# A change to a kernel

A Trainium2 kernel in Tile for eight cores. Each change is traced through the code before it is run; then its result is given, and at the end why.

## The inputs

From the reference program:

~~~python
D_MODEL = 1024
BATCH = 1
SEQ = 512
DEPTH = 1
SSM_HEADS = 16
SSM_HEAD_DIM = 64
SSM_D_INNER = SSM_HEADS * SSM_HEAD_DIM
SSM_GROUPS = 2
SSM_STATE = 128
SSM_CONV_DIM = SSM_D_INNER + 2 * SSM_GROUPS * SSM_STATE
GDN_HEADS = 8
GDN_HEAD_K = 128
GDN_HEAD_V = 128
GDN_K_DIM = GDN_HEADS * GDN_HEAD_K
GDN_V_DIM = GDN_HEADS * GDN_HEAD_V
GDN_QKV_DIM = 2 * GDN_K_DIM + GDN_V_DIM
CONV_K = 4
CHUNK = 64
FFN_HIDDEN = -(-8 * D_MODEL // (3 * 256)) * 256
EPS = 1e-6
IN_SPLIT_SIZES = (SSM_D_INNER, SSM_CONV_DIM, SSM_HEADS,
                  GDN_QKV_DIM, GDN_V_DIM, GDN_HEADS, GDN_HEADS,
                  D_MODEL, D_MODEL)
IN_DIM = sum(IN_SPLIT_SIZES)
IN_SPLIT_IDX = tuple(int(i) for i in np.cumsum(IN_SPLIT_SIZES)[:-1])
kernel_name = "hybrid_ssd_gdn_gated_merge_block"
_first_inputs = setup_float32
_narrow_inputs = setup_float32
~~~

The reference program's inputs, by name, type and shape, before any split over the cores:

~~~text
x: bfloat16 [1, 512, 1024]
norm_mix_w: bfloat16 [1, 1024]
w_in: bfloat16 [1, 1024, 8736]
ssm_conv_w: bfloat16 [1, 4, 1536]
ssm_conv_b: bfloat16 [1, 1536]
ssm_dt_bias: bfloat16 [1, 16]
ssm_a_log: bfloat16 [1, 16]
ssm_d: bfloat16 [1, 16]
ssm_norm_w: bfloat16 [1, 1024]
gdn_conv_w: bfloat16 [1, 4, 3072]
gdn_a_log: bfloat16 [1, 8]
gdn_dt_bias: bfloat16 [1, 8]
gdn_norm_w: bfloat16 [1, 128]
w_proj_ssm: bfloat16 [1, 1024, 1024]
w_proj_gdn: bfloat16 [1, 1024, 1024]
w_out: bfloat16 [1, 1024, 1024]
norm_ffn_w: bfloat16 [1, 1024]
w_ffn_in: bfloat16 [1, 1024, 5632]
w_ffn_down: bfloat16 [1, 2816, 1024]
final_norm_w: bfloat16 [1024]
~~~

## The kernel

This version passes the check below. Parts that the changes do not touch are left out, as marked.

~~~python
from concourse import mybir, bass
from concourse.alu_op_type import AluOpType as A
from concourse.replica_groups import PhysicalAddress, get_dma_mask_from_physical, logical_to_physical_core_id
F = mybir.ActivationFunctionType
BF = mybir.dt.bfloat16
F32 = mybir.dt.float32
SYNC = mybir.DependencyInfo(mybir.DependencyClass.Sync, mybir.DependencyReason.DATA)
NOSYNC = mybir.DependencyInfo(mybir.DependencyClass.NoSync, mybir.DependencyReason.SCHED_ONLY)
C_ZS, C_XS, C_B, C_C, C_DT = 0, 1024, 2048, 2304, 2560
C_Q, C_K, C_V = 2576, 3600, 4624
C_ZG, C_A, C_BETA = 5648, 6672, 6680
C_GS, C_GG = 6688, 7712
EPS = 1e-6
def input_shard_spec():
    ax = ("core_a", "core_b", "hbm")
    return {
        "ssm_dt_bias": (None, ax),
        "ssm_a_log": (None, ax),
        "ssm_d": (None, ax),
        "gdn_a_log": (None, ax),
        "gdn_dt_bias": (None, ax),
    }
def kernel(tc, ins, outs):
    nc = tc.nc
    V, S, PE, G = nc.vector, nc.scalar, nc.tensor, nc.gpsimd
# ... lines 26 to 28 left out
    def nosync(after, before):
        tc.add_manual_dep(after.ins, before.ins.name, NOSYNC, reason="act table phase")
    with tc.sbuf_pool(name="sb", bufs=1) as sb, tc.psum_pool(name="ps", bufs=1) as ps:
        _n = [0]
        def T(shape, dt=BF, name=None, tag=None, bufs=1):
            _n[0] += 1
            if tag:
                return sb.tile(shape, dt, name=name or f"t{_n[0]}", tag=tag, bufs=bufs)
            return sb.tile(shape, dt, name=name or f"t{_n[0]}")
        def TB(shape, dt=BF, name=None):
            return T(shape, dt, name, tag="two_k", bufs=24)
        def TT(shape=(128, 512), dt=BF):
            return T(list(shape), dt, tag="tmp", bufs=5)
        def P(tag, shape, dt=F32, bufs=2):
            _n[0] += 1
            return ps.tile(shape, dt, name=f"p{_n[0]}", tag=tag, bufs=bufs)
# ... lines 45 to 50 left out
        HS = [128, 128, 96]
        actR = [T([HS[t], 8, 64], name=f"actR{t}") for t in range(3)]
        bcx = nc.dram_tensor("bcx", [8, 64, 512], BF, kind="Internal").ap()
        shared = [bcx] + [t[:] for t in (gsR, ggR, ysR, ygR, x2t, rall, *actR)]
        with tc.collective(replica_groups=[list(range(8))], shared_outs=shared, sems=15) as cc:
            def a2a(dst, src, sem):
                inc = cc.remote_dma_broadcast_einops(dst[:], src[:], remote_sem=cc.sems[sem], rearrange="R p S f -> S p R f")
                cc.wait_inc(cc.sems[sem], inc, acquire=[dst[:]])
            def ag(dst, src, sem, pat):
                inc = cc.remote_dma_broadcast_einops(dst[:], src[:], remote_sem=cc.sems[sem], repeat=pat)
                cc.wait_inc(cc.sems[sem], inc, acquire=[dst[:]])
# ... lines 62 to 85 left out
            def wload(nm, off):
                w[nm] = TB([128, 8, 128], name="w_" + nm)
                nc.sync.dma_start(out=w[nm][:], in_=win[:, :, bass.ds(off, 128)])
# ... lines 89 to 125 left out
            def bload(**kw):
                d = nc.sync.dma_start(**kw)
                if len(bulk) >= 4:
                    tc.add_manual_dep(d.ins, bulk[-4].ins.name, SYNC, reason="bound the queue ahead of the exchanges")
                bulk.append(d)
                return d
# ... lines 132 to 162 left out
            for l in range(1, 7):
                MP = TB([128, 2, 4, 128], name=f"MP{l}")
# ... lines 165 to 172 left out
            S.preload_act_table_set("natural_log_exp_and_others")
            def nv(i):
                return i.rearrange("p a b -> p (a b)")
            ss = T([128, 5], F32, name="ss")
# ... lines 177 to 181 left out
            CW = {"q": 8, "k": 12, "v": 16, "bc": 20, "xs": 26}
            diag, hlast = {}, []
            def mkdiag(nm, eng):
                diag[nm] = T([128, 4, 128], name="dg_" + nm)
                for j in range(4):
                    cw = cols[:, CW[nm] + j:CW[nm] + j + 1]
                    if eng is V:
                        di = V.tensor_scalar(diag[nm][:, j, :], in0=ident[:], scalar1=cw, scalar2=None, op0=A.mult)
                        if hlast:
                            nosync(di, hlast[0])
                    else:
                        G.tensor_scalar(diag[nm][:, j, :], in0=ident[:], scalar1=cw, scalar2=1.0, op0=A.mult, op1=A.mult)
            def sqA(src, o):
                S.activation(junkA[:, 0:src.shape[1]], src, F.Square, accum_out=o)
            def sqV(src, o):
                V.scalar_tensor_tensor(junkV[:, 0:src.shape[1]], in0=src, scalar=1.0, in1=src, op0=A.mult, op1=A.mult, accum_out=o)
            def proj1(pm, nm, k):
                PE.matmul(pm[:], lhsT=w[nm][:, k, :], rhs=hT[:, k, :], start=(k == 0), stop=(k == 7))
            ENG = mybir.EngineType
            with tc.manual_schedule(engines={ENG.PE, ENG.DVE, ENG.Activation}):
# ... lines 202 to 212 left out
                PE.transpose(pc[:, 20:25], brow[:], ident[0:5, 0:5])
                S.activation(lnr[:], ss[:, 0:4], F.Ln, scale=1.0 / 1024, bias=epsc[:, 0:1])
                S.activation(rst[:], lnr[:], F.Exp, scale=-0.5)
                for c in range(4):
                    V.tensor_scalar(dr[c][:], in0=ident[:], scalar1=rst[:, c:c + 1], scalar2=None, op0=A.mult)
                V.tensor_copy(cols[:, 0:25], pc[:, 0:25])
                pab = P("cA", [128, 4, 4])
                pmk = P("mm", [128, 512])
                def hproj(k):
                    for c in range(4):
                        PE.matmul(pab[:, c, :], lhsT=hT[:, k, c * 128:(c + 1) * 128], rhs=wab[:, k, :],
                                  start=(k == 0 and c == 0), stop=(k == 7), skip_group_check=True)
                    proj1(pmk, "k", k)
                for k in range(8):
                    pt = P("cB" if k % 2 else "ms", [128, 4, 128])
                    for c in range(4):
                        PE.matmul(pt[:, c, :], lhsT=xt[c][:, k * 128:(k + 1) * 128], rhs=dr[c][:], start=True, stop=True)
                    if k % 2:
                        S.activation(hT[:, k, :], nv(pt[:]), F.Copy, scale=cols[:, k:k + 1])
                    else:
                        hv = V.tensor_scalar(hT[:, k, :], in0=nv(pt[:]), scalar1=cols[:, k:k + 1], scalar2=None, op0=A.mult)
                    if k >= 3:
                        hproj(k - 3)
# ... lines 236 to 242 left out
            man.__enter__()
            fillq = []
            def fill(n=1):
                for _ in range(n):
                    if fillq:
                        fillq.pop(0)()
            st = {}
            def f_proj(nm, post):
                def f(k):
                    if k == 0:
                        st[nm] = P("mm", [128, 512])
                    proj1(st[nm], nm, k)
                    if k == 7 and post is not None:
                        post(st[nm])
                return [lambda k=k: f(k) for k in range(8)]
            def f_conv(i, nm, post):
                def f(j):
                    if j == 0:
                        st["c" + nm] = P("ms", [128, 512])
                    PE.matmul(st["c" + nm][:], lhsT=diag[nm][:, j, :], rhs=ub[i][:, j:j + 512], start=(j == 0), stop=(j == 3))
                    if j == 3:
                        post(st["c" + nm])
                return [lambda j=j: f(j) for j in range(4)]
            def ucopy(i, pm, eng):
                return (S.copy if eng is S else V.tensor_copy)(ub[i][:, 3:515], pm[:])
            u4 = T([128, 4, 4], F32)
            V.tensor_tensor(u4[:, :, 0:3], pab[:, :, 0:3], bias4[:].unsqueeze(1).to_broadcast([128, 4, 3]), op=A.add)
            u4i = V.tensor_scalar(u4[:, :, 3], in0=pab[:, :, 3], scalar1=-1.0, scalar2=None, op0=A.mult)
            nosync(ucopy(0, pmk, V), u4i)
            mkdiag("bc", V)
            mkdiag("q", G)
            bch = T([128, 1], F32)
            nosync(V.tensor_scalar(bch[:], in0=cols[:, 24:25], scalar1=0.5, scalar2=None, op0=A.mult), hv)
            pbc = P("mm", [128, 256])
            def bcproj(k):
                for hf in range(2):
                    PE.matmul(pbc[hf * 64:(hf + 1) * 64], lhsT=w["bc"][:, k, :], rhs=hT[:, k, hf * 256:(hf + 1) * 256],
                              start=(k == 0), stop=(k == 7), skip_group_check=True)
# ... lines 281 to 283 left out
            S.activation(ab3[:], u4[:], F.Abs)
            S.activation(en3[:], ab3[:], F.Exp, scale=-1.0)
            last_ln = S.activation(l3[:], en3[:], F.Ln, bias=1.0)
            pxt = S.preload_act_table_set("exp_and_others")
            nosync(pxt, last_ln)
            explist = []
            def xact(*a, **kw):
                i = S.activation(*a, **kw)
                nosync(i, pxt)
                explist.append(i)
                return i
            V.scalar_tensor_tensor(sp3[:], in0=u4[:], scalar=0.0, in1=l3[:], op0=A.max, op1=A.add)
            gv = T([128, 3, 4], F32, name="gv")
            V.scalar_tensor_tensor(gv[:], in0=sp3[:, :, 0:3].rearrange("p c h -> p h c"), scalar=-1.0,
# ... lines 298 to 301 left out
            beta = T([128, 4], F32)
            xact(beta[:], sp3[:, :, 3], F.Exp, scale=-1.0)
            late = []
            qf = f_proj("q", lambda pm: late.append(ucopy(1, pm, V)))
            KQ = T([128, 2, 512], name="KQ")
            def tsilu(dst, pcv):
                th = T([128, 512], F32, tag="f2k", bufs=2)
                xact(th[:], pcv[:], F.Tanh, scale=0.5)
                return V.scalar_tensor_tensor(dst, in0=th[:], scalar=1.0, in1=pcv[:], op0=A.add, op1=A.mult)
            for f in f_conv(0, "k", lambda pcv: tsilu(KQ[:, 0, :], pcv)):
                f()
            for k in (6, 7):
# ... lines 314 to 317 left out
            for i, m in enumerate((tri, ones)):
                PE.matmul(pg[:, i, :], lhsT=m[:], rhs=nv(ghi[:]), start=True, stop=False)
                PE.matmul(pg[:, i, :], lhsT=m[:], rhs=nv(glo[:]), start=False, stop=True)
            EG, E = [None] * 2, [None] * 3
            def rows(h, tag):
                pr = P(tag, [128, 4, 128])
                for c in range(4):
                    PE.matmul(pr[:, c, :], lhsT=ghi[:, h, c:c + 1].to_broadcast([128, 128]), rhs=tri[:], start=(c == 0), stop=False,
                              skip_group_check=True)
                    PE.matmul(pr[:, c, :], lhsT=glo[:, h, c:c + 1].to_broadcast([128, 128]), rhs=tri[:], start=False, stop=True,
                              skip_group_check=True)
                return pr
            def decay(h, pr):
                PE.matmul(pr[:], lhsT=ident[:], rhs=neg[:].unsqueeze(1).to_broadcast([128, 4, 128]), start=False, stop=True,
                          skip_group_check=True)
                E[h] = T([128, 4, 128], name=f"E{h}")
                for c in range(4):
                    xact(E[h][:, c, :], pr[:, c, :], F.Exp, bias=ngc[:, h * 4 + c:h * 4 + c + 1])
# ... lines 336 to 340 left out
            V.tensor_tensor(cc3[:, 1, :], cc3[:, 2, :], cc3[:, 0, :], op=A.subtract)
            pr2 = rows(2, "cA")
            decay(2, pr2)
            silus = []
            pls = [None]
            mp1 = []
            def silu(o, i, **kw):
                if pls[0] is None:
                    pls[0] = S.preload_act_table_set("silu_and_others")
                    for a in explist + mp1:
                        nosync(pls[0], a)
                a = S.activation(o, i, F.Silu, **kw)
                nosync(a, pls[0])
                silus.append(a)
                return a
            vT, BT, CT, xsT = (T([128, 512], name=n) for n in ("vT", "BT", "CT", "xsT"))
            zg, zs = T([128, 512], name="zg"), T([128, 512], name="zs")
            pcb = P("ms", [128, 256])
            for j in range(4):
                PE.matmul(pcb[:], lhsT=diag["bc"][:, j, :], rhs=ubc[:, j:j + 256], start=(j == 0), stop=(j == 3))
            xth = T([128, 512], F32, tag="f2k", bufs=2)
            xh, th_ = xth[:, 0:256], xth[:, 256:512]
            xact(xh[:], pcb[:], F.Identity, scale=0.5, bias=bch[:, 0:1])
            xact(th_[:], xh[:], F.Tanh)
            bcs = T([64, 512], name="bcs")
            for f in qf[0:1]:
                f()
            sqk = TT()
            V.tensor_tensor(sqk[:], KQ[:, 0, :], KQ[:, 0, :], op=A.mult)
            AKk, AKq = T([128, 4, 128], name="AKk"), T([128, 4, 128], name="AKq")
            pss = P("cB", [128, 4])
# ... lines 372 to 374 left out
            for c in range(4):
                s_ = slice(c * 128, (c + 1) * 128)
                PE.matmul(pk[:, c], lhsT=KQ[:, 0, s_], rhs=KQ[:, 0, s_], start=True, stop=True)
            for f in qf[1:8]:
                f()
            ex3 = T([128, 3, 12], F32, name="ex3")
            xact(ex3[:], cc3[:], F.Exp)
            sse, rec, Dc, sqs = (T([128, 4], F32) for _ in range(4))
            V.tensor_scalar(sse[:], in0=pss[:], scalar1=4.0 * EPS, scalar2=None, op0=A.add)
            V.reciprocal(rec[:], sse[:])
            V.tensor_tensor(Dc[:], rec[:], beta[:], op=A.mult)
            G.tensor_tensor(sqs[:], sse[:], half[:], op=A.pow)
            for c in range(4):
                akl = V.scalar_tensor_tensor(AKk[:, c], in0=pk[:, c], scalar=Dc[:, c:c + 1], in1=E[2][:, c], op0=A.mult, op1=A.mult)
            def b4(t):
                return t[:].unsqueeze(1).to_broadcast([128, 4, 128])
            M[0] = TT((128, 4, 128))
            V.tensor_tensor(M[0][:], AKk[:], b4(lmask[0]), op=A.mult)
            UT = TB([128, 2, 4, 128], name="UT")
            Ut, Tt = UT[:, 0], UT[:, 1]
            uti = V.tensor_tensor(Ut, M[0][:], b4(ident), op=A.add)
            defer = list(late)
            m1i = V.tensor_tensor(M[1], AKk[:], b4(lmask[1]), op=A.mult)
            nosync(m1i, uti)
            for hf in range(2):
                defer.append(V.scalar_tensor_tensor(bcs[:, hf * 256:(hf + 1) * 256], in0=th_[hf * 64:(hf + 1) * 64], scalar=1.0,
                                                    in1=xh[hf * 64:(hf + 1) * 64], op0=A.add, op1=A.mult))
            ag(bcx, bcs, 14, "R p f -> S R p f")
            bt_ = G.dma_start(out=BT[:], in_=bcx[bass.ds(grp * 2, 2)].rearrange("r p f -> (r p) f"))
            ct_ = G.dma_start(out=CT[:], in_=bcx[bass.ds(grp * 2 + 4, 2)].rearrange("r p f -> (r p) f"))
            for l in range(2, 7):
                mi = (V if l < 4 else G).tensor_tensor(M[l], AKk[:], b4(lmask[l]), op=A.mult)
                if l < 4:
                    defer.append(mi)
            p2 = P("cB", [128, 64], BF)
            PE.transpose(p2[:, 0:5], srow[:], ident[0:5, 0:5])
            PE.transpose(p2[:, 18:35], lrow[:], ident[0:17, 0:17])
            defer.append(V.tensor_copy(cols[:, 26:31], p2[:, 0:5]))
            defer.append(V.tensor_copy(cols[:, 38:55], p2[:, 18:35]))
            def egs(h, tag):
                pr = rows(h, tag)
                EG[h] = T([128, 512], name=f"EG{h}")
                xact(EG[h][:], nv(pr[:]), F.Exp)
                return pr
            pr0, pr1 = egs(0, "cA"), egs(1, "ms")
            decay(0, pr0)
            decay(1, pr1)
            TAG = ("cA", "cB")
            for hf in range(2):
                pt = P(TAG[hf], [128, 2, 128])
                for c in range(2):
                    PE.matmul(pt[:, c], lhsT=Ut[:, hf * 2 + c], rhs=ident[:], start=True, stop=True)
                tti = V.tensor_copy(Tt[:, hf * 2:hf * 2 + 2], pt[:])
            for i_ in defer:
                nosync(i_, tti)
            for f in f_conv(1, "q", lambda pcv: tsilu(KQ[:, 1, :], pcv)):
                f()
            for nm in ("v", "xs"):
                mkdiag(nm, G if nm == "v" else V)
            VK = T([128, 4, 2, 128], name="VK")
            kd, qn = T([128, 4, 128], name="kd"), T([128, 4, 128], name="qn")
            nege, kds = T([128, 4], F32), T([128, 4], F32)
            V.tensor_scalar(nege[:], in0=ex3[:, 0, 8:12], scalar1=-1.0, scalar2=None, op0=A.mult)
            V.tensor_tensor(kds[:], ex3[:, 1, 8:12], Dc[:], op=A.mult)
            dgq = T([128, 4, 128], name="dgq")
            for c in (1, 2, 3):
                G.tensor_scalar(dgq[:, c], in0=ident[:], scalar1=ex3[:, 0, 8 + c:9 + c], scalar2=1.0, op0=A.mult, op1=A.mult)
            qsq = T([128, 512], name="qsq")
            G.tensor_tensor(qsq[:], KQ[:, 1, :], KQ[:, 1, :], op=A.mult)
            fillq += f_proj("v", lambda pm: ucopy(0, pm, S))
            xf = f_proj("xs", lambda pm: ucopy(1, pm, S))
            fillq += xf[0:4]
            fillq += f_conv(0, "v", lambda pcv: silu(vT[:], pcv[:]))
            fillq += xf[4:8]
            zf = f_proj("zs", lambda pm: silu(zs[:], pm[:]))
            fillq += zf[0:3]
            fillq += f_conv(1, "xs", lambda pcv: silu(xsT[:], pcv[:], bias=cols[:, 30:31]))
            fillq += zf[3:8]
            zgi = []
            def zgpost(pm):
                silu(zg[:], pm[:])
                zgi.append(G.tensor_scalar(zg[:], in0=zg[:], scalar1=cols[:, 54:55], scalar2=1.0, op0=A.mult, op1=A.mult))
            fillq += f_proj("zg", zgpost)
            fillq += f_proj("gs", None)
            fillq += f_proj("gg", None)
            pkn = P("ms", [128, 4, 128], BF)
            for c in range(4):
                PE.transpose(pkn[:, c, :], KQ[:, 0, c * 128:(c + 1) * 128], ident[:])
            for c in range(4):
                V.tensor_scalar(VK[:, c, 1, :], in0=pkn[:, c, :], scalar1=nege[:, c:c + 1], scalar2=None, op0=A.mult)
                S.activation(kd[:, c, :], pkn[:, c, :], F.Copy, scale=kds[:, c:c + 1])
            fill(2)
            def ev(ap3, b, odd):
                return ap3.rearrange("p c (n h r) -> p c n h r", h=2, r=b)[:, :, :, odd, :]
            for l in range(1, 7):
                b = 1 << l
                for hf in range(2):
                    hs = slice(hf * 2, hf * 2 + 2)
                    pp = P(TAG[hf], [128, 2, 64])
                    for c in range(2):
                        rhs = Tt[:, hf * 2 + c].rearrange("p (n h r) -> p n h r", h=2, r=b)[:, :, 0, :]
                        PE.matmul(pp[:, c], lhsT=M[l][:, hf * 2 + c], rhs=rhs, start=True, stop=True)
                    cp = S.copy(ev(Pb[l][:, hs], b, 0), pp[:].rearrange("p c (n r) -> p c n r", r=b))
                    if l == 1:
                        mp1.append(cp)
                fill(2)
                for hf in range(2):
                    hs = slice(hf * 2, hf * 2 + 2)
                    ptu = P(TAG[hf], [128, 2, 2, 64])
                    for c in range(2):
                        cg = hf * 2 + c
                        if l < 6:
                            rhs = Pb[l][:, cg].rearrange("p (n h r) -> p n h r", h=2, r=b)[:, :, 0, :]
                            PE.matmul(ptu[:, 0, c], lhsT=Ut[:, cg], rhs=rhs, start=True, stop=True)
                    for c in range(2):
                        cg = hf * 2 + c
                        rhs = Ut[:, cg].rearrange("p (n h r) -> p n h r", h=2, r=b)[:, :, 1, :]
                        PE.matmul(ptu[:, 1, c], lhsT=Pb[l][:, cg], rhs=rhs, start=True, stop=True)
                    if l < 6:
                        tv = ev(Tt[:, hs], b, 0)
                        V.tensor_tensor(tv, ptu[:, 0].rearrange("p c (n r) -> p c n r", r=b), tv, op=A.add)
                    uv = ev(Ut[:, hs], b, 1)
                    V.tensor_tensor(uv, ptu[:, 1].rearrange("p c (n r) -> p c n r", r=b), uv, op=A.add)
                if l == 3:
                    pq = P("ms", [128, 4, 128])
                    for c in range(4):
                        s_ = slice(c * 128, (c + 1) * 128)
                        PE.matmul(pq[:, c], lhsT=KQ[:, 0, s_], rhs=KQ[:, 1, s_], start=True, stop=True)
                    for c in range(4):
                        V.scalar_tensor_tensor(AKq[:, c], in0=pq[:, c], scalar=Dc[:, c:c + 1], in1=E[2][:, c], op0=A.mult, op1=A.mult)
                if l == 5:
                    pbn = P("ms", [128, 4, 128], BF)
                    for c in range(4):
                        PE.transpose(pbn[:, c, :], BT[:, c * 128:(c + 1) * 128], ident[:])
                    Bn = T([128, 4, 128], name="Bn")
                    S.copy(Bn[:], pbn[:])
                if l == 6:
                    pcb = P("ms", [128, 4, 128])
                    for c in range(4):
                        PE.matmul(pcb[:, c, :], lhsT=BT[:, c * 128:(c + 1) * 128], rhs=CT[:, c * 128:(c + 1) * 128], start=True, stop=True)
                    Mh, Cg = [], []
                    for h in range(2):
                        m = T([128, 4, 128], name=f"Mh{h}")
                        V.tensor_tensor(m[:], pcb[:], E[h][:], op=A.mult)
                        Mh.append(m)
                        cg = T([128, 512], name=f"Cg{h}")
                        G.tensor_tensor(cg[:], CT[:], EG[h][:], op=A.mult)
                        Cg.append(cg)
                if l == 2:
                    pqn = P("ms", [128, 4, 128], BF)
                    for c in (1, 2, 3):
                        PE.transpose(pqn[:, c, :], KQ[:, 1, c * 128:(c + 1) * 128], ident[:])
                    S.copy(qn[:, 1:4], pqn[:, 1:4])
                fill(3)
            pxn = P("ms", [128, 4, 2, 64], BF)
            for c in range(4):
                PE.transpose(nv(pxn[:, c]), xsT[:, c * 128:(c + 1) * 128], ident[:])
            xdt, xdec = T([128, 4, 2, 64], name="xdt"), T([128, 4, 2, 64], name="xdec")
            last_sb = V.tensor_tensor(xdt[:], pxn[:], sp3[:, :, 0:2].unsqueeze(3).to_broadcast([128, 4, 2, 64]), op=A.mult)
            last_pool = G.tensor_tensor(xdec[:], xdt[:], ex3[:, 1, 0:8].rearrange("p (h c) -> p c h", h=2).unsqueeze(3).to_broadcast([128, 4, 2, 64]),
                            op=A.mult)
            pvn = P("ms", [128, 4, 128], BF)
            for c in range(4):
                PE.transpose(pvn[:, c, :], vT[:, c * 128:(c + 1) * 128], ident[:])
            for c in range(4):
                V.tensor_scalar(VK[:, c, 0, :], in0=pvn[:, c, :], scalar1=sqs[:, c:c + 1], scalar2=None, op0=A.mult)
            fill(3)
            XW = T([128, 4, 2, 128], name="XW")
            for hf in range(2):
                px = P(TAG[hf], [128, 2, 2, 128])
                for c in range(2):
                    PE.matmul(px[:, c], lhsT=Ut[:, hf * 2 + c], rhs=VK[:, hf * 2 + c], start=True, stop=True)
                if hf == 0:
                    S.copy(XW[:, 0:2], px[:])
                else:
                    V.tensor_copy(XW[:, 2:4], px[:])
            fill(4)
            pst = P("ms", [128, 3, 128])
            for c in range(3):
                PE.matmul(pst[:, c, :], lhsT=Bn[:, c, :], rhs=nv(xdec[:, c]), start=True, stop=True)
            Sm = [None] * 4
            Sm[1] = T([128, 2, 64], name="Sm1")
            S.copy(nv(Sm[1][:]), pst[:, 0, :])
            for c in (1, 2):
                Sm[c + 1] = T([128, 2, 64], name=f"Sm{c + 1}")
                for h in range(2):
                    V.scalar_tensor_tensor(Sm[c + 1][:, h, :], in0=Sm[c][:, h, :], scalar=ex3[:, 2, h * 4 + c:h * 4 + c + 1],
                                           in1=pst[:, c, h * 64:(h + 1) * 64], op0=A.mult, op1=A.add)
            Sg = [None] + [T([128, 128], name=f"Sg{c}") for c in range(1, 4)]
            Ph = T([128, 2, 128], name="Ph")
            pS = P("cA", [128, 128])
            pPh = P("cB", [128, 2, 128])
            PE.matmul(pS[:], lhsT=kd[:, 0], rhs=XW[:, 0, 0], start=True, stop=True)
            for c in (1, 2):
                PE.matmul(pPh[:, c - 1], lhsT=XW[:, c, 1], rhs=kd[:, c], start=True, stop=True)
            S.copy(Sg[1][:], pS[:])
            for c in (1, 2):
                V.scalar_tensor_tensor(Ph[:, c - 1], in0=ident[:], scalar=ex3[:, 2, 8 + c:9 + c], in1=pPh[:, c - 1],
                                       op0=A.mult, op1=A.add)
            pZ = P("cB", [128, 3, 128])
            for c in (1, 2, 3):
                PE.matmul(pZ[:, c - 1], lhsT=XW[:, c, 1], rhs=AKq[:, c], start=True, stop=False)
                PE.matmul(pZ[:, c - 1], lhsT=qn[:, c], rhs=dgq[:, c], start=False, stop=True)
            Z = T([128, 3, 128], name="Z")
            S.copy(Z[:], pZ[:])
            fill(3)
            for c in (1, 2):
                pS_ = P("cA", [128, 128])
                PE.matmul(pS_[:], lhsT=kd[:, c], rhs=XW[:, c, 0], start=True, stop=False)
                PE.matmul(pS_[:], lhsT=Ph[:, c - 1], rhs=Sg[c][:], start=False, stop=True)
                S.copy(Sg[c + 1][:], pS_[:])
                fill(3)
            py = P("ms", [128, 4, 128])
            for c in range(4):
                for h in range(2):
                    o = py[h * 64:(h + 1) * 64, c, :]
                    PE.matmul(o, lhsT=xdt[:, c, h, :], rhs=Mh[h][:, c, :], start=True, stop=(c == 0))
                    if c:
                        PE.matmul(o, lhsT=Sm[c][:, h, :], rhs=Cg[h][:, c * 128:(c + 1) * 128], start=False, stop=True)
            ysum = TT()
            dcf = T([128, 1], F32)
            nosync(V.tensor_copy(dcf[:], dcol[:]), last_sb)
            V.scalar_tensor_tensor(ysum[:], in0=xsT[:], scalar=dcf[:], in1=nv(py[:]), op0=A.mult, op1=A.add)
            ys = T([128, 8, 64], name="ys")
            V.tensor_tensor(nv(ys[:]), ysum[:], zs[:], op=A.mult)
            a2a(ysR, ys, 0)
            po = P("cB", [128, 4, 128])
            for c in range(4):
                PE.matmul(po[:, c, :], lhsT=XW[:, c, 0], rhs=AKq[:, c], start=True, stop=(c == 0))
                if c:
                    PE.matmul(po[:, c, :], lhsT=Sg[c][:], rhs=Z[:, c - 1], start=False, stop=True)
            osq = TT()
            S.activation(osq[:], nv(po[:]), F.Square, scale=0.5)
            pn = P("cA", [128, 512])
            sd128 = T([128, 128], name="sd128")
            V.tensor_scalar(sd128[:], in0=ones[:], scalar1=0.064 * 0.064, scalar2=None, op0=A.mult)
            PE.matmul(pn[:], lhsT=sd128[:], rhs=qsq[:], start=True, stop=False)
            fill(1)
            PE.matmul(pn[:], lhsT=ones[:], rhs=osq[:], start=False, stop=True)
            while fillq:
                fill(1)
            man.__exit__(None, None, None)
            pl = S.preload_act_table_set("natural_log_exp_and_others")
            for a in silus:
                nosync(pl, a)
            def lact(*a, **kw):
                i = S.activation(*a, **kw)
                nosync(i, pl)
                return i
            e1s = {}
            def gate_clamp(nm):
                e1s[nm] = T([128, 512], F32, tag="f2k", bufs=2)
                V.tensor_scalar(e1s[nm][:], in0=st[nm][:], scalar1=-80.0, scalar2=None, op0=A.max)
            def gate_act(nm, dst, sem):
                e1 = e1s[nm]
                lact(e1[:], e1[:], F.Exp, scale=-1.0)
                lact(e1[:], e1[:], F.Ln, bias=1.0)
                sg = T([128, 8, 64], name="sg_" + nm)
                lact(nv(sg[:]), e1[:], F.Exp, scale=-1.0)
                a2a(dst, sg, sem)
            def gate_act1(nm):
                lact(e1s[nm][:], e1s[nm][:], F.Exp, scale=-1.0)
            def gate_ln(nm):
                lact(e1s[nm][:], e1s[nm][:], F.Ln, bias=1.0)
            def gate_sig(nm, dst, sem):
                sg = T([128, 8, 64], name="sg_" + nm)
                lact(nv(sg[:]), e1s[nm][:], F.Exp, scale=-1.0)
                a2a(dst, sg, sem)
            with tc.manual_schedule(engines={ENG.PE, ENG.DVE, ENG.Activation}):
                gate_clamp("gs")
                gate_act1("gs")
                lno = T([128, 512], F32, tag="f2k", bufs=2)
                lact(lno[:], pn[:], F.Ln, scale=1.0 / 128, bias=epsc[:, 1:2])
                Rg = T([128, 512], name="Rg")
                lact(Rg[:], lno[:], F.Exp, scale=-0.5)
                gate_ln("gs")
                sn0 = 46
                ysw = TT((128, 8, 64))
                G.tensor_tensor(ysw[:], ysR[:], cols[:, sn0:sn0 + 8].unsqueeze(2).to_broadcast([128, 8, 64]), op=A.mult)
                sq = TT((128, 8, 64))
                V.tensor_tensor(sq[:], ysR[:], ysR[:], op=A.mult)
                psn = P("ms", [128, 2, 64])
                for g in range(2):
                    for r in range(4):
                        PE.matmul(psn[:, g, :], lhsT=ones[:], rhs=sq[:, g * 4 + r, :], start=(r == 0), stop=(r == 3))
                pxo = P("ms", [128, 8, 64], BF)
                for k in range(8):
                    PE.transpose(pxo[:, k, :], xo[0:64, k * 128:(k + 1) * 128], ident[0:64, 0:64])
                lns = T([128, 2, 64], F32)
                i_ = S.activation(lns[:], psn[:], F.Ln, scale=1.0 / 512, bias=epsc[:, 0:1])
                nosync(i_, pl)
                rs = T([128, 2, 64])
                S.activation(rs[:], lns[:], F.Exp, scale=-0.5)
                gate_sig("gs", gsR, 1)
                yt = TT()
                V.scalar_tensor_tensor(yt[:], in0=nv(po[:]), scalar=0.5, in1=Rg[:], op0=A.mult, op1=A.mult)
                yg = T([128, 8, 64], name="yg")
                V.tensor_tensor(nv(yg[:]), yt[:], zg[:], op=A.mult)
                a2a(ygR, yg, 3)
                ysn = T([128, 2, 4, 64])
                V.tensor_tensor(ysn[:], ysw[:].rearrange("p (g r) f -> p g r f", g=2),
                                rs[:].unsqueeze(2).to_broadcast([128, 2, 4, 64]), op=A.mult)
                gate_clamp("gg")
                gate_act1("gg")
                gate_ln("gg")
                gate_sig("gg", ggR, 2)
# ... lines 681 to 684 left out
            for c in range(4):
                cs = slice(c * 32, c * 32 + 32)
                nosync(V.tensor_copy(quad[cs].rearrange("p (b c) -> p b c", b=4), ident[cs, cs].unsqueeze(1).to_broadcast([32, 4, 32])), last_sb)
            wfr = T([128, 8, 192], name="wfr")
            for gu in range(2):
                for a, b, o in ((256, 320, gu * 64), (320, 352, 128 + gu * 32)):
                    nosync(G.tensor_copy(wfr[:, :, o:o + b - a], wf[:, :, gu, a:b]), zgi[0])
            first = []
            def tproj(wt, rhs, hf, tag):
                pm = P(tag, [128, 4, 64])
                for m in range(4):
                    for k in range(8):
                        mm = hf * 4 + m
                        first.append(PE.matmul(pm[:, m, :], lhsT=wt[:, k, mm * 128:(mm + 1) * 128], rhs=rhs(k), start=(k == 0), stop=(k == 7)))
                return pm
            wd = [[None] * 8 for _ in range(3)]
            dsrc = ins["w_ffn_down"][0].rearrange("(r h) c -> h r c", h=352)
            def wdload(i, gate=None):
                t, r = (0, 2, 1)[i // 8], i % 8
                wd[t][r] = TB([128, 1024], name=f"wd{t}_{r}")
                d = bload(out=wd[t][r][0:HS[t]], in_=dsrc[t * 128:t * 128 + HS[t], r])
                if gate is not None:
                    tc.add_manual_dep(d.ins, gate.ins.name, SYNC, reason="bulk load after the exchange")
# ... lines 708 to 712 left out
            for hf in range(2):
                hs = slice(hf * 4, hf * 4 + 4)
                pS_ = tproj(wps, lambda k: ysn[:, k // 4, k % 4, :], hf, "mm")
                V.tensor_tensor(m1[:, hs], pS_[:], gsR[:, hs], op=A.mult)
            for hf in range(2):
                hs = slice(hf * 4, hf * 4 + 4)
                pG_ = tproj(wpg, lambda k: ygR[:, k, :], hf, "mm")
                V.tensor_tensor(m2[:, hs], pG_[:], ggR[:, hs], op=A.mult)
                if hf == 0:
# ... lines 722 to 727 left out
            def x2res(q):
                hf, m0 = q // 2, q % 2 * 2
                V.tensor_tensor(x2b[q][:], pms[q][:], xoT[:, q * 2:q * 2 + 2, :], op=A.add)
                V.tensor_tensor(sq2[:, q * 2:q * 2 + 2, :], x2b[q][:], x2b[q][:], op=A.mult)
            pms = [P("cA" if i < 2 else "cB", [128, 2, 64]) for i in range(4)]
            def wout(hf, m, ks):
                mm = hf * 4 + m
                for k in ks:
                    PE.matmul(pms[mm // 2][:, mm % 2, :], lhsT=wo[:, k, mm * 128:(mm + 1) * 128], rhs=mg[:, k, :],
                              start=(k == 0 and mm % 2 == 0), stop=(k == 7), skip_group_check=True)
# ... lines 738 to 755 left out
            def xk(k):
                return x2q[k // 2][:, k % 2].rearrange("p r f -> p (r f)")
            fl = []
            rf2 = T([128, 256], name="rf2")
            acts = [TT((128, 8, 64))[0:HS[t]] for t in range(3)]
            def silu(dst, src):
                i_ = S.activation(dst, src, F.Silu)
                nosync(i_, pl2)
                fl.append(i_)
            pts = {t: (P("mm", [128, 512]), P("ms", [128, 512])) for t in (0,)}
            for q in range(4):
                for gu in range(2):
                    for k in (q * 2, q * 2 + 1):
                        x2i = PE.matmul(pts[0][gu][:], lhsT=wf[:, k, gu, 0:128], rhs=xk(k), start=(k == 0), stop=(k == 7))
                if q == 0:
                    for i in range(12, 24):
                        wdload(i, x2i)
                    pr2 = P("ms", [128, 64])
                    for k in range(8):
                        PE.matmul(pr2[:], lhsT=ones[:], rhs=sq2[:, k, :], start=(k == 0), stop=(k == 7))
                    ln2, rr = T([128, 64], F32), T([128, 64], name="rr")
                    i_ = S.activation(ln2[:], pr2[:], F.Ln, scale=1.0 / 1024, bias=epsc[:, 0:1])
                    nosync(i_, pl)
                    e2 = S.activation(rr[:], ln2[:], F.Exp, scale=-0.5)
                    ag(rall, rr, 8, "R p f -> S p R f")
                    pl2 = S.preload_act_table(F.Silu)
                    nosync(pl2, e2)
            pd = [P("cA", [128, 256]) for _ in range(2)]
            for h in range(2):
                for c in range(4):
                    for m in range(2):
                        PE.matmul(pd[h][c * 32:(c + 1) * 32, m * 128:(m + 1) * 128], lhsT=x2b[c][:, m, h * 32:(h + 1) * 32], rhs=ident[:],
                                  start=(m == 0), stop=False, skip_group_check=True)
            for t in (0, 2, 1):
                av = acts[t][:].rearrange("p a b -> p (a b)")
                if t == 2:
                    pc, pq = P("mm", [128, 512]), P("ms", [128, 256])
                    for k in range(8):
                        PE.matmul(pc[:], lhsT=wfr[:, k, 0:128], rhs=xk(k), start=(k == 0), stop=(k == 7))
# ... lines 795 to 816 left out
                else:
                    if t not in pts:
                        pts[t] = P("mm", [128, 512]), P("ms", [128, 512])
                        for gu in range(2):
                            for k in range(8):
# ... lines 822 to 830 left out
            def down(t, r, h):
                for c in range(4):
                    PE.matmul(pd[h][c * 32:(c + 1) * 32], lhsT=actR[t][:, r, h * 32:(h + 1) * 32],
                              rhs=wd[t][r][0:HS[t], c * 256:(c + 1) * 256], start=False, stop=(t == 1 and r == 7), skip_group_check=True)
            pl3 = S.preload_act_table_set("natural_log_exp_and_others")
            for a in fl:
                nosync(pl3, a)
            sfs = []
            def fsq(h):
                jk = TT((128, 256))
                sf = T([128, 1], F32)
                nosync(S.activation(jk[:], pd[h][:], F.Square, accum_out=sf[:]), pl3)
                sfs.append(sf)
            of = [T([128, 256], name=f"of{i}") for i in range(2)]
            def fnorm(h):
                pf = P("ms", [128, 1])
                PE.matmul(pf[:], lhsT=quad[:], rhs=sfs[h][:], start=True, stop=True)
                lf, rfin = T([128, 1], F32), T([128, 1], F32)
                S.activation(lf[:], pf[:], F.Ln, scale=1.0 / 1024, bias=epsc[:, 0:1])
                S.activation(rfin[:], lf[:], F.Exp, scale=-0.5)
                V.scalar_tensor_tensor(of[h][:], in0=pd[h][:], scalar=rfin[:], in1=fwb[:], op0=A.mult, op1=A.mult)
            for t, h in ((0, 0), (2, 0), (0, 1), (1, 0)):
# ... lines 853 to 882 left out
~~~

## The check

Each version is built for the chip and then run in the instruction-level simulator with its race detector on. The run must end, and the outputs must be finite and agree with the reference within bounds. A version can fail by a data race, a semaphore race, a deadlock, NaN or inf, wrong values, a read of memory that it has not written, or a refusal by the build. The simulator fills memory that was never written with NaN and refuses most reads of bytes that still belong to an earlier tile. Tile gives a tile its slot at its first write; tiles of one tag take their slots in the order in which the code first writes them, while other ready work may be reordered; a deadlock over slots is found when the kernel is built.

## Change 1, to the kernel above

~~~diff
--- before.py
+++ after.py
@@ -416,9 +416,7 @@
                 EG[h] = T([128, 512], name=f"EG{h}")
                 xact(EG[h][:], nv(pr[:]), F.Exp)
                 return pr
-            pr0, pr1 = egs(0, "cA"), egs(1, "ms")
-            decay(0, pr0)
-            decay(1, pr1)
+            pr0 = egs(0, "ms")
             TAG = ("cA", "cB")
             for hf in range(2):
                 pt = P(TAG[hf], [128, 2, 128])
@@ -427,8 +425,7 @@
                 tti = V.tensor_copy(Tt[:, hf * 2:hf * 2 + 2], pt[:])
             for i_ in defer:
                 nosync(i_, tti)
-            for f in f_conv(1, "q", lambda pcv: tsilu(KQ[:, 1, :], pcv)):
-                f()
+            pr1 = egs(1, "ms")
             for nm in ("v", "xs"):
                 mkdiag(nm, G if nm == "v" else V)
             VK = T([128, 4, 2, 128], name="VK")
@@ -439,9 +436,10 @@
             dgq = T([128, 4, 128], name="dgq")
             for c in (1, 2, 3):
                 G.tensor_scalar(dgq[:, c], in0=ident[:], scalar1=ex3[:, 0, 8 + c:9 + c], scalar2=1.0, op0=A.mult, op1=A.mult)
-            qsq = T([128, 512], name="qsq")
-            G.tensor_tensor(qsq[:], KQ[:, 1, :], KQ[:, 1, :], op=A.mult)
-            fillq += f_proj("v", lambda pm: ucopy(0, pm, S))
+            vf = f_proj("v", lambda pm: ucopy(0, pm, S))
+            fillq += vf[0:2]
+            fillq += f_conv(1, "q", lambda pcv: tsilu(KQ[:, 1, :], pcv))
+            fillq += vf[2:8]
             xf = f_proj("xs", lambda pm: ucopy(1, pm, S))
             fillq += xf[0:4]
             fillq += f_conv(0, "v", lambda pcv: silu(vT[:], pcv[:]))
@@ -457,13 +455,6 @@
             fillq += f_proj("zg", zgpost)
             fillq += f_proj("gs", None)
             fillq += f_proj("gg", None)
-            pkn = P("ms", [128, 4, 128], BF)
-            for c in range(4):
-                PE.transpose(pkn[:, c, :], KQ[:, 0, c * 128:(c + 1) * 128], ident[:])
-            for c in range(4):
-                V.tensor_scalar(VK[:, c, 1, :], in0=pkn[:, c, :], scalar1=nege[:, c:c + 1], scalar2=None, op0=A.mult)
-                S.activation(kd[:, c, :], pkn[:, c, :], F.Copy, scale=kds[:, c:c + 1])
-            fill(2)
             def ev(ap3, b, odd):
                 return ap3.rearrange("p c (n h r) -> p c n h r", h=2, r=b)[:, :, :, odd, :]
             for l in range(1, 7):
@@ -477,6 +468,9 @@
                     cp = S.copy(ev(Pb[l][:, hs], b, 0), pp[:].rearrange("p c (n r) -> p c n r", r=b))
                     if l == 1:
                         mp1.append(cp)
+                if l == 1:
+                    decay(0, pr0)
+                    decay(1, pr1)
                 fill(2)
                 for hf in range(2):
                     hs = slice(hf * 2, hf * 2 + 2)
@@ -495,14 +489,33 @@
                         V.tensor_tensor(tv, ptu[:, 0].rearrange("p c (n r) -> p c n r", r=b), tv, op=A.add)
                     uv = ev(Ut[:, hs], b, 1)
                     V.tensor_tensor(uv, ptu[:, 1].rearrange("p c (n r) -> p c n r", r=b), uv, op=A.add)
+                if l == 2:
+                    pkn = P("ms", [128, 4, 128], BF)
+                    for c in range(4):
+                        PE.transpose(pkn[:, c, :], KQ[:, 0, c * 128:(c + 1) * 128], ident[:])
+                    for c in range(4):
+                        V.tensor_scalar(VK[:, c, 1, :], in0=pkn[:, c, :], scalar1=nege[:, c:c + 1], scalar2=None, op0=A.mult)
+                        S.activation(kd[:, c, :], pkn[:, c, :], F.Copy, scale=kds[:, c:c + 1])
                 if l == 3:
+                    qsq = T([128, 512], name="qsq")
+                    G.tensor_tensor(qsq[:], KQ[:, 1, :], KQ[:, 1, :], op=A.mult)
                     pq = P("ms", [128, 4, 128])
                     for c in range(4):
                         s_ = slice(c * 128, (c + 1) * 128)
                         PE.matmul(pq[:, c], lhsT=KQ[:, 0, s_], rhs=KQ[:, 1, s_], start=True, stop=True)
                     for c in range(4):
                         V.scalar_tensor_tensor(AKq[:, c], in0=pq[:, c], scalar=Dc[:, c:c + 1], in1=E[2][:, c], op0=A.mult, op1=A.mult)
+                if l == 4:
+                    pqn = P("ms", [128, 4, 128], BF)
+                    for c in (1, 2, 3):
+                        PE.transpose(pqn[:, c, :], KQ[:, 1, c * 128:(c + 1) * 128], ident[:])
+                    S.copy(qn[:, 1:4], pqn[:, 1:4])
                 if l == 5:
+                    pvn = P("ms", [128, 4, 128], BF)
+                    for c in range(4):
+                        PE.transpose(pvn[:, c, :], vT[:, c * 128:(c + 1) * 128], ident[:])
+                    for c in range(4):
+                        V.tensor_scalar(VK[:, c, 0, :], in0=pvn[:, c, :], scalar1=sqs[:, c:c + 1], scalar2=None, op0=A.mult)
                     pbn = P("ms", [128, 4, 128], BF)
                     for c in range(4):
                         PE.transpose(pbn[:, c, :], BT[:, c * 128:(c + 1) * 128], ident[:])
@@ -520,11 +533,6 @@
                         cg = T([128, 512], name=f"Cg{h}")
                         G.tensor_tensor(cg[:], CT[:], EG[h][:], op=A.mult)
                         Cg.append(cg)
-                if l == 2:
-                    pqn = P("ms", [128, 4, 128], BF)
-                    for c in (1, 2, 3):
-                        PE.transpose(pqn[:, c, :], KQ[:, 1, c * 128:(c + 1) * 128], ident[:])
-                    S.copy(qn[:, 1:4], pqn[:, 1:4])
                 fill(3)
             pxn = P("ms", [128, 4, 2, 64], BF)
             for c in range(4):
@@ -533,11 +541,6 @@
             last_sb = V.tensor_tensor(xdt[:], pxn[:], sp3[:, :, 0:2].unsqueeze(3).to_broadcast([128, 4, 2, 64]), op=A.mult)
             last_pool = G.tensor_tensor(xdec[:], xdt[:], ex3[:, 1, 0:8].rearrange("p (h c) -> p c h", h=2).unsqueeze(3).to_broadcast([128, 4, 2, 64]),
                             op=A.mult)
-            pvn = P("ms", [128, 4, 128], BF)
-            for c in range(4):
-                PE.transpose(pvn[:, c, :], vT[:, c * 128:(c + 1) * 128], ident[:])
-            for c in range(4):
-                V.tensor_scalar(VK[:, c, 0, :], in0=pvn[:, c, :], scalar1=sqs[:, c:c + 1], scalar2=None, op0=A.mult)
             fill(3)
             XW = T([128, 4, 2, 128], name="XW")
             for hf in range(2):
@@ -596,7 +599,7 @@
             nosync(V.tensor_copy(dcf[:], dcol[:]), last_sb)
             V.scalar_tensor_tensor(ysum[:], in0=xsT[:], scalar=dcf[:], in1=nv(py[:]), op0=A.mult, op1=A.add)
             ys = T([128, 8, 64], name="ys")
-            V.tensor_tensor(nv(ys[:]), ysum[:], zs[:], op=A.mult)
+            ysi = V.tensor_tensor(nv(ys[:]), ysum[:], zs[:], op=A.mult)
             a2a(ysR, ys, 0)
             po = P("cB", [128, 4, 128])
             for c in range(4):
@@ -624,7 +627,7 @@
             e1s = {}
             def gate_clamp(nm):
                 e1s[nm] = T([128, 512], F32, tag="f2k", bufs=2)
-                V.tensor_scalar(e1s[nm][:], in0=st[nm][:], scalar1=-80.0, scalar2=None, op0=A.max)
+                return V.tensor_scalar(e1s[nm][:], in0=st[nm][:], scalar1=-80.0, scalar2=None, op0=A.max)
             def gate_act(nm, dst, sem):
                 e1 = e1s[nm]
                 lact(e1[:], e1[:], F.Exp, scale=-1.0)
@@ -641,10 +644,10 @@
                 lact(nv(sg[:]), e1s[nm][:], F.Exp, scale=-1.0)
                 a2a(dst, sg, sem)
             with tc.manual_schedule(engines={ENG.PE, ENG.DVE, ENG.Activation}):
-                gate_clamp("gs")
-                gate_act1("gs")
+                nosync(gate_clamp("gs"), ysi)
                 lno = T([128, 512], F32, tag="f2k", bufs=2)
                 lact(lno[:], pn[:], F.Ln, scale=1.0 / 128, bias=epsc[:, 1:2])
+                gate_act1("gs")
                 Rg = T([128, 512], name="Rg")
                 lact(Rg[:], lno[:], F.Exp, scale=-0.5)
                 gate_ln("gs")
~~~

### Trace

1. The hunks in order.
- `egs`/`decay`: `pr0, pr1 = egs(0, "cA"), egs(1, "ms")` and both `decay` calls become `pr0 = egs(0, "ms")`. PSUM tags cA and ms.
- After `Tt`: the eager q convolution goes and `pr1 = egs(1, "ms")` comes in.
- `fillq`: `qsq` leaves; the queue starts with `vf[0:2]`, four q convolution steps, `vf[2:8]`.
- The `pkn` block and its following `fill(2)` are removed.
- Level 1: `decay(0, pr0)`, `decay(1, pr1)` after the `pp` loop.
- Level 2 gains `pkn`; level 3 gains `qsq`; level 4 gains `pqn` (taken from level 2); level 5 gains `pvn` (taken from after `xdec`).
- `ysi` names the `ys` multiply; `gate_clamp` returns its instruction.
- `nosync(gate_clamp("gs"), ysi)`, and `gate_act1("gs")` moves after `lno`.

2. Do `pr0` and `pr1` hold both ms slots while something between needs one? `P` gives `bufs=2`, so ms has two banks. Between the second `egs` and the decays come `pt` (cA, cB, emitted before `pr1`) and the level-1 `pp` (`P(TAG[hf], ...)`, cA, cB). No ms tile is created there. Earlier ms tiles such as `pcb` have their last reader, `xact(xh[:], pcb[:], ...)`, already emitted. The next ms tile is `st["cq"]`, made by a fill after both decays. No slot cycle arises.

3. Does accumulation in `pr0` and `pr1` survive the longer wait? `rows` starts with `start=(c == 0)` and `decay` adds with `start=False`. The Trainium skill's PSUM page says `first_mm` clears bits over the bank it writes, and that ScalarE and VectorE do not change them. Between, the matmuls write cA, cB and the other ms bank. Each `pr` keeps a bank to itself, so the add of `neg` lands on the row sums. The read by `xact(EG[h][:], nv(pr[:]), F.Exp)` precedes the decay write in program order and Tile tracks that order. Closed.

4. The queue by number. After the change it holds:
- 1 to 2: v projection, k = 0, 1.
- 3 to 6: q convolution, j = 0 to 3.
- 7 to 12: v projection, k = 2 to 7.
- 13 to 16: `xf[0:4]`.
- 17 to 20: v convolution.
- 21 to 24: `xf[4:8]`.
- 25 to 27: `zf[0:3]`.
- 28 to 31: xs convolution, j = 0 to 3.
- 32 to 36: `zf[3:8]`; then zg, gs and gg, 8 each, to 60.
Each level pops `fill(2)` after `pp` and `fill(3)` at its end, five in all.

5. The first trips. Level 1 pops 1 to 2 after the decays, then 3 to 5 (q j = 0, 1, 2). Level 2 pops 6 and 7: item 6 is q j = 3, whose `post` runs `tsilu` into `KQ[:, 1, :]`. Then `pkn` is made. Does it find a slot? The ms order is `pr0`, `pr1`, `cq`, `pkn`; `pkn` takes the bank of `pr1`, whose decay readers are emitted. `nege` and `kds`, which it reads, are written before the loop. `VK` and `kd` are first read at `px` and `pS`, after the loop. Closed.

6. Is `KQ[:, 1, :]` written before its moved readers? `qsq` and `pq` run at level 3, `pqn` at level 4; item 6 ran in level 2. Closed. `qsq` is read by the `pn` matmul much later, and `dgq` and `qn` by `pZ`. GpSimd reads `KQ` in SBUF, which is legal.

7. The ub buffers. Items 3 to 6 read `ub[1]`; the xs `ucopy(1, pm, S)` overwrites it at item 24. The v `ucopy(0, ...)` is item 12, before item 17 reads `ub[0]`. `mkdiag` for v and xs stands before both uses. Closed.

8. The middle trips. Level 3 pops 11, 12, then 13 to 15. Level 4 pops 16, 17, then 18 to 20; item 20 is v j = 3, with `silu(vT[:], pcv[:])`. Level 5 pops 21, 22, and only then emits the moved `pvn`, which transposes `vT`. Item 20 precedes it, so `vT` is written. `sqs` is written before the loop. Closed.

9. Activation tables. The first `silu` is item 20 in level 4; the preload there depends on `explist + mp1`. The decays are level 1 and the q `Tanh` is item 6, so all exponential-set instructions are listed by then. Closed.

10. The last trips. Level 5 ends by popping 23, 24, 25. Level 6 pops 26, 27 after `pp`, and 28, 29, 30 at its end. Six levels times five is 30. Item 31, xs j = 3, is still queued when the loop ends.

11. Who reads `xsT` next? Directly after the loop stands `PE.transpose(nv(pxn[:, c]), xsT[:, c * 128:(c + 1) * 128], ident[:])`, with no fill between. The only printed writer of `xsT` is `silu(xsT[:], pcv[:], bias=cols[:, 30:31])`, the `post` of `f_conv(1, "xs", ...)`, reached only by `if j == 3`, that is item 31. It is popped by the `fill(3)` after `last_pool`, later than the four transposes in program order.

12. Does the old count agree with this? Before the change the queue was four items shorter ahead of the xs convolution: v 8, xf 4, v convolution 4, xf 4, zf 3, so its last step was item 27. The old pops before `pxn` were the removed `fill(2)` plus 30, or 32. 32 is at least 27, so `xsT` was written. The change adds four items ahead and drops two pops: 31 against 30. The miss is by one.

13. Could anything still order the write first? Dependencies are taken from the order in which accesses are traced, so the transposes have no writer to wait for; the later `silu` gets only a write-after-read edge. The tile has its own name and no shared tag, so it has no earlier contents and, at the read, no first write that gave it a slot. Tile's in-order sections also keep the PE order. The left-out lines lie outside this stretch, and those before it come before `fillq` is filled.

14. Remaining places, briefly. The `cxs` tile is open in one ms bank while `pxn` takes the other after `Mh` has read `pcb`; no cycle. `nosync(gate_clamp("gs"), ysi)` points to an earlier VectorE instruction. `e1s["gs"]` and `lno` use the two f2k slots as before, and `gate_act1` still precedes `gate_ln`. Closed.

15. Weighing. PSUM slots, tables and the other moved reads close. One fault stands, on every schedule: the `pxn` transposes read `xsT` before its only write, because 30 pops do not reach item 31. The expected failure is a read of a never-written tile. The same read could surface as a builder refusal or as a deadlock, since the slot is given only at the first write, or as NaN; the read of unwritten memory is the most direct form.

Verdict before the run: it reads memory that it has not written, or goes out of bounds (chance of passing: 3 in 100).

### Result

The version produced NaN or inf.

~~~text
concourse.bass_interp.WorkerFailure: Worker process crashed during simulation: 1 (exit code 1), 2 (exit code 1), 3 (exit code 1), 4 (exit code 1), 5 (exit code 1), 6 (exit code 1), 7 (exit code 1), 8 (exit code 1)
Worker 1 raised bass_rust.NonfiniteError: p188_876 has 65536 nan elements, 100%
(The other workers' errors are in this exception's `raised`, and on stderr.)
~~~

## Trying a fix

Steps 10 to 13 found this fault. The message's 65536 NaN elements, 100%, fit `pxn`: 128 x 4 x 2 x 64 = 65536. The number in `p188_876` cannot be recounted over left-out lines. A repair needs one more pop, item 31, before the transposes.

~~~diff
--- before.py
+++ after.py
@@ -535,4 +535,5 @@
                         Cg.append(cg)
                 fill(3)
+            fill(1)
             pxn = P("ms", [128, 4, 2, 64], BF)
             for c in range(4):
~~~

The 31st pop runs xs j = 3 and its `silu`, so `xsT` has a traced writer before the transposes. The convolution's ms bank also gains its reader before `pxn` is made. Later pops reach item 34 and then 38, so `zs`, finished by item 36, is ready for `ys`. The `while fillq` loop drains the rest. No tile is added. The remaining risk is a second fault past the point where the run stopped, which the printed lines do not suggest. Chance of passing: 90 in 100.

The patched version passed the check.

The size in the message does not single out `pxn`, since other PSUM tiles such as `pbn` also hold 65536 elements; the count of the pops and this pass do. The pass confirms that popping item 31 before `pxn` removes the NaN; the patched version was not run on a chip. The patch cures the fault: `silu` into `xsT` is now traced before the transposes, which wait for it. The q convolution stays in the queue. Given up is one filler step behind `pxn`, since xs j = 3 now comes ahead of it. Another place is the `zf` split: fewer `zs` steps queued ahead of the xs convolution would bring its last step inside the 30 pops.

## Why change 1 failed

Tile takes its dependencies from the order in which accesses are traced, so a read traced before the write does not wait for it. The check's rule that unwritten memory holds NaN then shows in what the four transposes make from `xsT`; the later read of `xsT` for `ysum` is traced after the write.

Before the change these lines were protected by a margin of five pops: the q convolution ran outside the queue, and an extra `fill(2)` stood before the loop.

On a chip (not run) the transposes would take whatever bytes lay in `xsT`, and `xdt` and `ys` would be wrong, so this is harm and not only the checker's objection.

The trace in hindsight. The forecast of a failure and its cause were right; the form named in the verdict, a read of unwritten memory, was not the one reported. Steps 10 and 11 decided the cause, and their counts hold, as do step 12's. The message reports NaN, which step 15 listed among the forms but ranked below an unwritten read reported as such; the simulator let the read run and caught the NaN in the transposed result. That also settles step 15's doubts: the build did not refuse the kernel, and no deadlock over slots came first. Step 13's "no first write that gave it a slot" did not keep the read from reaching the simulator. Step 2 misplaces `pt`: it lists it between the second `egs` and the decays, while the code, and the step's own bracket, put it before `pr1`; its conclusion stands, since `pt` uses cA and cB. The trace named no second fault, and the pass of the patched version showed none.

To carry over. When work is moved into a filler queue that is popped a fixed number of times, or a pop is removed, recount the queue position of every step whose result is read outside the queue, and compare it with the pops traced before that read.
